# A change to a kernel

A Trainium2 kernel in raw Bass. Each change is traced through the code before it is run; then its result is given, and at the end why.

## The inputs

From the reference program:

~~~python
D_MODEL = 2048
BATCH = 1
SEQ = 256
DEPTH = 2
HEAD_DIM = 128
N_HEADS = D_MODEL // HEAD_DIM
N_HEADS_A = N_HEADS // 2
N_HEADS_B = N_HEADS - N_HEADS_A
N_HEADS_C = N_HEADS
DILATED_CONFIGS = ((128, 1), (512, 4), (2048, 16))
MOBA_BLOCK = 256
MOBA_TOPK = 3
MOBA_Q_CHUNK = 16
FOX_Q_BLOCK = 128
FORGET_BIAS_MEAN = 2.0
ROT_DIM = HEAD_DIM // 4
ROPE_THETA = 500000.0
MEM_TOKENS = 256
MEM_HEADS = 4
MEM_HEAD_DIM = 128
D_FF = ((8 * D_MODEL // 3 + 255) // 256) * 256
CONV_WIDTH = 3
RMS_EPS = 1e-6
N_EVEN = (DEPTH + 1) // 2
N_ODD = DEPTH // 2
kernel_name = "hybrid_dilated_moba_fox_trunk"
_drawn_inputs = setup_inputs
def setup_inputs(seed: int = 0) -> dict:
    key = jax.random.key(seed)
    ks = jax.random.split(key, 24)
    f32 = jnp.float32
    def nrm(k, shape, fan_in):
        return jax.random.normal(k, shape, f32) * (fan_in ** -0.5)
    def gain(k, shape):
        return 1.0 + 0.02 * jax.random.normal(k, shape, f32)
    w_ab = (N_HEADS_A + N_HEADS_B) * HEAD_DIM
    w_c = N_HEADS_C * HEAD_DIM
    w_m = MEM_HEADS * MEM_HEAD_DIM
    x = jax.random.normal(ks[0], (BATCH, SEQ, D_MODEL), f32)
    mem = jax.random.normal(ks[1], (BATCH, MEM_TOKENS, D_MODEL), f32)
    positions = (jax.random.randint(ks[2], (BATCH, 1), 0, 1024, dtype=jnp.int32)
                 + jnp.arange(SEQ, dtype=jnp.int32)[None, :])
    return {
        "x": x,
        "mem": mem,
        "positions": positions,
        "w_in_ab": nrm(ks[3], (N_EVEN, D_MODEL, 3 * w_ab), D_MODEL),
        "w_out_ab": nrm(ks[4], (N_EVEN, w_ab, D_MODEL), w_ab),
        "w_in_c": nrm(ks[5], (N_ODD, D_MODEL, 3 * w_c + N_HEADS_C), D_MODEL),
        "b_f": FORGET_BIAS_MEAN + 0.5 * jax.random.normal(ks[6], (N_ODD, N_HEADS_C), f32),
        "w_out_c": nrm(ks[7], (N_ODD, w_c, D_MODEL), w_c),
        "g_mix_pre": gain(ks[8], (DEPTH, D_MODEL)),
        "g_mix_post": gain(ks[9], (DEPTH, D_MODEL)),
        "g_mem_kv": gain(ks[10], (DEPTH, D_MODEL)),
        "g_mem_pre": gain(ks[11], (DEPTH, D_MODEL)),
        "g_mem_post": gain(ks[12], (DEPTH, D_MODEL)),
        "w_mq": nrm(ks[13], (DEPTH, D_MODEL, w_m), D_MODEL),
        "w_mk": nrm(ks[14], (DEPTH, D_MODEL, w_m), D_MODEL),
        "w_mv": nrm(ks[15], (DEPTH, D_MODEL, w_m), D_MODEL),
        "w_mo": nrm(ks[16], (DEPTH, w_m, D_MODEL), w_m),
        "g_ffn_pre": gain(ks[17], (DEPTH, D_MODEL)),
        "g_ffn_post": gain(ks[18], (DEPTH, D_MODEL)),
        "w_up": nrm(ks[19], (DEPTH, D_MODEL, 2 * D_FF), D_MODEL),
        "conv_w": nrm(ks[20], (DEPTH, CONV_WIDTH, 2 * D_FF), CONV_WIDTH),
        "conv_b": 0.02 * jax.random.normal(ks[21], (DEPTH, 2 * D_FF), f32),
        "w_down": nrm(ks[22], (DEPTH, D_FF, D_MODEL), D_FF),
    }
def setup_inputs(seed=0):
    import zlib
    import numpy as np
    out = dict(_drawn_inputs(seed))
    spreads = {}
    factors = {'g_mix_post': 2.809,
     'g_mem_pre': 3.643,
     'g_mem_post': 3.461,
     'g_ffn_pre': 3.033,
     'g_ffn_post': 4.301,
     'conv_b': 3.005}
    for name, (base, spread) in spreads.items():
        noise = np.random.default_rng([zlib.crc32(name.encode()), seed]).standard_normal(out[name].shape)
        drawn = base * np.exp(spread * noise) if base else spread * noise
        out[name] = __import__('jax').numpy.asarray(drawn.astype(out[name].dtype))
    for name, factor in factors.items():
        out[name] = (out[name] * factor).astype(out[name].dtype)
    return out
~~~

## The kernel

This version passes the check below. Parts that the changes do not touch are left out, as marked.

~~~python
from contextlib import ExitStack
import numpy as np
import concourse.bass as bass
from concourse import mybir
F32 = mybir.dt.float32
F32R = mybir.dt.float32r
I32 = mybir.dt.int32
ALU = mybir.AluOpType
ACT = mybir.ActivationFunctionType
AX = mybir.AxisListType
P = 128
D = 2048
SEQ = 256
HALF = 2
KT = D // P
HEADS = D // P
# ... lines 17 to 22 left out
SLAB_KT = 2
# ... lines 24 to 36 left out
SCALE = float(P) ** -0.5
# ... lines 38 to 41 left out
W0, W1 = P, SEQ
def layer_slabs():
    at, start = 0, {}
# ... lines 45 to 51 left out
def build(nc, x, mem, positions, w_in_ab, w_out_ab, w_in_c, b_f, w_out_c,
# ... lines 53 to 58 left out
    with ctx:
# ... lines 60 to 63 left out
        def place(name, shape, dtype=F32, at=None):
            size = 4 * int(np.prod(shape[1:]))
            offset = cursor[0] if at is None else at
            if at is None:
                cursor[0] += (size + 31) // 32 * 32
                assert cursor[0] <= base + ARENA, (name, cursor[0] - base, ARENA)
            return nc.alloc_sbuf_tensor_at(name, shape, dtype, offset=offset)
# ... lines 71 to 75 left out
        a_hl = place("a_hl", [P, KT, 2, SEQ], F32R)
        a_hi, a_lo = a_hl[:, :, 0, :], a_hl[:, :, 1, :]
        y_at = cursor[0]
        yg = place("yg", [P, HALF, D])
        u_stage = place("u_stage", [P, HALF, N], at=y_at)
        u_gate = place("u_gate", [P, 4, SEQ], at=y_at)
        u_val = place("u_val", [P, 4, SEQ], at=y_at + 4096)
        conv_gate = place("conv_gate", [P, 4, SEQ], at=y_at + 8192)
        conv_val = place("conv_val", [P, 4, SEQ], at=y_at + 12288)
# ... lines 85 to 87 left out
        big_at = cursor[0]
        hid_hi = place("hid_hi", [P, FF_KT, SEQ], F32R)
        hid_lo = place("hid_lo", [P, FF_KT, SEQ], F32R)
        KB = 1024
        qkT = place("qkT", [P, 2 * HEADS, SEQ], at=big_at)
        v_sb = place("v_sb", [P, HALF, D], at=big_at + 32 * KB)
        m_hi = place("m_hi", [P, KT, SEQ], F32R, at=big_at + 48 * KB)
        m_lo = place("m_lo", [P, KT, SEQ], F32R, at=big_at + 64 * KB)
# ... lines 96 to 102 stand in the diff
        mq_stage = place("mq_stage", [P, HALF, N], at=big_at + 12 * KB)
        mprob = place("mprob", [P, MEM_HEADS, 2 * SEQ], at=big_at + 16 * KB)
        mprobT = place("mprobT", [P, MEM_HEADS, 2 * SEQ], at=big_at + 24 * KB)
        qk_stage = place("qk_stage", [P, 2, HALF, N], at=y_at)
        rope_t = place("rope_t", [P, 4, HALF, 4, ROT_HALF], at=y_at + 8 * KB)
        ang = place("ang", [P, 6, HALF, ROT_HALF], at=y_at + 10 * KB + 512)
        pos_i = place("pos_i", [P, HALF], I32, at=y_at + 11 * KB + 512)
        pos_f = place("pos_f", [P, HALF], at=y_at + 11 * KB + 544)
        invf = place("invf", [P, ROT_HALF], at=y_at + 11 * KB + 576)
        mem_in = place("mem_in", [P, HALF, N], at=y_at + 12 * KB)
        mk_stage = place("mk_stage", [P, HALF, N], at=y_at + 12 * KB)
# ... lines 114 to 126 stand in the diff
        ident = place("ident", [P, P])
        gT = place("gT", [P, len(GAINS), LAYERS, KT])
# ... lines 129 to 135 stand in the diff
        acc = ctx.enter_context(nc.psum_tensor("acc", [P, 2, HALF, N], F32))
        tp = ctx.enter_context(nc.psum_tensor("tp", [P, 2, N], F32))
        aux = ctx.enter_context(nc.psum_tensor("aux", [P, 2, N], F32))
        made = {}
        def sem(name):
            if name not in made:
                made[name] = ctx.enter_context(nc.semaphore(name))
            return made[name]
        raw_landed = [sem(f"raw_landed_{i}") for i in range(RING)]
        hi_ready = sem("hi_ready")
        lo_ready = sem("lo_ready")
        slab_used = sem("slab_used")
        x_turned_landed = [sem(f"x_turned_landed_{kt}") for kt in range(SLAB_KT)]
        x_turned_landed += [sem(f"x_turned_landed_slab_{s}") for s in range(1, KT // SLAB_KT)]
        zeros_set = sem("zeros_set")
        warmed = sem("warmed")
        m_turned_landed = [sem(f"m_turned_landed_{m}") for m in range(KT // SLAB_KT)]
        x_landed = [sem(f"x_landed_{c}") for c in range(D_GROUPS)]
# ... lines 154 to 159 stand in the diff
        PER_LAYER = dict(
            xT=11, a_hi=22, a_lo=22, x_sq=8, xc=4, rstd=1, y_half=4, y_sq=8, yc=6, y_rstd=2, yg_done=8,
            g_landed_0=32, g_landed_1=32, x_new=16,
            qk_t=8, qk_ev_a=8, qk_ev_d=8, qk_st_a=8, qk_st_d=8, v_ev_a=4, v_ev_d=4,
            tables_landed=48, s=16, s_max=32, row_max=16, exp=32, recip=16, p=32, p_t=16,
# ... lines 165 to 169 left out
        def LS(layer, name):
            return sem(name)
        def LV(layer, name, value):
            return sem(name), value + layer * PER_LAYER.get(name, 0)
        def stat(row, a, b):
            return stats[:, row, a:b]
        NORM_STEPS = KT // SLAB_KT
# ... lines 177 to 196 left out
        for L in range(LAYERS):
# ... lines 198 to 203 left out
        def S(sub, name):
            return sem(f"{sub[0]}_{name}")
        def SV(sub, name, value):
            before = 0 if sub[0] == "mix" and name in ("x_new", "xT", "a_hi", "a_lo") else PER_LAYER.get(name, 0)
            return sem(f"{sub[0]}_{name}"), value + sub[1] * before
        def gain(sub, kt):
            return gT[:, PRE[sub[0]], sub[1], kt:kt + 1]
        def pair_heads(q):
            return (2 * q, 2 * q + 1) if 0 <= q < HEADS // 2 else ()
# ... lines 213 to 224 left out
        def _(sp):
            def slab(n, s, src):
                if not (isinstance(n, int) and n < RING):
                    sp.wait_ge(lo_ready, n - (RING - 1))
                sp.dma_start(raw[:, s], src.rearrange("(j p) n -> p j n", p=P)).then_inc(raw_landed[s], 16)
# ... lines 230 to 241 left out
            sp.dma_start(raw[:, 0, 0, :], w_in_ab[0][0:P, 0:N]).then_inc(first_w[0], 16)
            w_ins, w_outs = (w_in_ab[0], w_in_c[0]), (w_out_ab[0], w_out_c[0])
            for L in range(LAYERS):
# ... lines 245 to 247 left out
                for s in range(GS):
                    if L == 0 and s == 0:
                        sp.dma_start(raw[:, 0, 1, :], w_in[P:2 * P, 0:N]).then_inc(raw_landed[0], 16)
                        continue
                    slab(qkv + s, (qkv + s) % RING, w_in[s * SLAB_KT * P:(s + 1) * SLAB_KT * P, 0:N])
                if L:
                    sp.wait_ge(slab_used, n0)
# ... lines 255 to 261 stand in the diff
                groups(qkv + GS, w_in, [N], GS)
                if L == 0:
                    load_tables()
                pair = 2 * GS
# ... lines 266 to 273 left out
                if L:
                    sp.wait_ge(*LV(L, "qk_t", 8))
                    sp.dma_start(wf_raw[:], w_in[:, 3 * D:3 * D + HEADS].rearrange("(t p) n -> p t n", p=P))\
                        .then_inc(small, 16)
                    sp.dma_start(bf_sb[:], b_f[0].rearrange("(h o) -> h o", o=1)).then_inc(small, 16)
# ... lines 279 to 294 left out
            for h in range(HALF):
                for c in range(D_GROUPS):
                    sp.wait_ge(sem("final_x"), D_GROUPS * h + c + 1)
                    sp.dma_start(out[0, h * P:(h + 1) * P, c * N:(c + 1) * N], x_sb[:, h, c * N:(c + 1) * N])\
                        .then_inc(out_stored, 16)
            sp.wait_ge(out_stored, 16 * HALF * D_GROUPS)
        @block.scalar
        def _(act):
            def split(n, s):
# ... lines 304 to 306 left out
                act.activation(w_hi[:, s], raw[:, s], ACT.Copy).then_inc(hi_ready, 1)
# ... lines 308 to 320 left out
            def load_rope():
                act.dma_start(ident[:], identity).then_inc(ident_landed, 16)
# ... lines 323 to 332 left out
            def norm_hi(sub, i):
                act.wait_ge(*SV(sub, "xT", i + 1))
                for j in range(SLAB_KT):
                    bank, kt, cols = item_tile(sub, i, j)
                    act.activation(a_hi[:, kt, cols], bank, ACT.Copy, scale=gain(sub, kt)).then_inc(S(sub, "a_hi"), 1)
# ... lines 338 to 414 left out
            for L in range(LAYERS):
                n0 = L * LAYER_SLABS
                mix, mm, ffn = ("mix", L), ("mem", L), ("ffn", L)
                if L == 0:
                    act.dma_start(gT[:].rearrange("p a l k -> p (a l k)"), gains).then_inc(gains_landed, 16)
                    for kt in range(SLAB_KT):
                        act.dma_start(x_t[:, kt, :], x_turned[0, :, kt, :]).then_inc(x_turned_landed[kt], 16)
# ... lines 422 to 425 left out
                    act.activation(w_hi[:, 0, 0, :], raw[:, 0, 0, :], ACT.Copy).then_inc(first_w[1], 1)
                    act.wait_ge(gains_landed, 16)
                    act.wait_ge(x_turned_landed[0], 16)
                    act.activation(a_hi[:, 0, :], x_t[:, 0, :], ACT.Copy, scale=gain(SUBS[0], 0)).then_inc(first_a[0], 1)
                    act.wait_ge(raw_landed[0], 16)
                    act.activation(w_hi[:, 0, 1, :], raw[:, 0, 1, :], ACT.Copy).then_inc(hi_ready, 1)
                    act.wait_ge(x_turned_landed[1], 16)
                    act.activation(a_hi[:, 1, :], x_t[:, 1, :], ACT.Copy, scale=gain(SUBS[0], 1)).then_inc(first_a[0], 1)
# ... lines 434 to 457 left out
                def first_group(n):
                    for s in range(GS):
# ... lines 460 to 463 left out
                        if s == 3:
                            act.wait_ge(sem("angles"), 1)
                            act.activation(sin_t[:], ang[:, 4], ACT.Sin).then_inc(sem("tables"), 1)
                            act.activation(cos_t[:], ang[:, 5], ACT.Sin, bias=half_pi[:], scale=-1.0)\
                                .then_inc(sem("tables"), 1)
# ... lines 469 to 481 left out
                def v_evac(vg):
                    act.wait_ge(slab_used, n0 + PHASE["qkv"] + (9 + vg) * GS)
                    act.activation(v_sb[:, 0, vg * N:(vg + 1) * N], acc[:, vg % 2, 0, :], ACT.Copy,
                                   scale=stat(1, 0, 1)).then_inc(LS(L, "v_ev_a"), 1)
                def load_mem(c):
                    act.dma_start(mem_in[:], mem[0, :, c * N:(c + 1) * N].rearrange("(h p) n -> p h n", p=P))\
                        .then_inc(sem("mem_landed"), 16)
# ... lines 489 to 491 left out
                def mem_step(q):
# ... lines 493 to 499 left out
                    if r in (1, 2):
                        m = 2 * c + r - 1
                        act.wait_ge(m_turned_landed[m], 16 * (L + 1))
                        for j in range(SLAB_KT):
                            kt = SLAB_KT * m + j
                            act.activation(m_hi[:, kt, :], m_t[:, kt, :], ACT.Copy,
                                           scale=gT[:, 1, L, kt:kt + 1]).then_inc(LS(L, "m_hi"), 1)
                    if r == 2 and L == 0:
                        act.wait_ge(sem("mem_landed"), 16 * (c + 1))
                        for h in range(HALF):
                            square(mem_in[:, h, :], h, c, (0, 8), junk, sem("mem_sq"))
                        if c + 1 < D_GROUPS:
                            act.wait_ge(sem("mem_sq"), HALF * (c + 1))
                            load_mem(c + 1)
                for vg in range(4):
                    for s in range(GS):
                        if s == 0:
                            if vg == 0:
                                qk_evac(7, 1)
                            else:
                                v_evac(vg - 1)
# ... lines 521 to 528 stand in the diff
                            act.wait_ge(*LV(L, "fe", 1))
                            act.activation(fabs[:], fabs[:], ACT.Ln, bias=1.0).then_inc(LS(L, "fe"), 1)
                        mem_step((vg - 1) * GS + s)
                        ahead(n + (8 + vg) * GS + s)
                def o_hi(h):
                    act.wait_ge(*LV(L, "o_t", h + 1))
                    act.activation(a_hi[:, h, :], acc[:, 1, h % 2, 0:SEQ], ACT.Copy).then_inc(LS(L, "o_hi"), 1)
                def probs(h):
                    act.wait_ge(*LV(L, "row_max", h + 1))
                    o = 8 * (h % 4)
                    for t, (a, b) in enumerate(((0, W0), (W0, W0 + W1))):
                        act.activation(prob[:, h % 4, a:b], prob[:, h % 4, a:b], ACT.Exp,
                                       bias=stats[:, 2, o + 2 + t:o + 3 + t],
                                       accum_out=stats[:, 2, o + 4 + t:o + 5 + t]).then_inc(LS(L, "exp"), 1)
                def prob_store(h):
                    act.wait_ge(*LV(L, "p_t", h + 1))
# ... lines 545 to 555 stand in the diff
                def m_evac(n_done, par, dst, scale, done):
                    act.wait_ge(slab_used, n_done)
                    act.activation(dst[:, 0, :], acc[:, par, 0, :], ACT.Copy, scale=scale).then_inc(done, 1)
                n = n0 + PHASE["mk"]
# ... lines 560 to 565 stand in the diff
                        act.wait_ge(sem("m_rstd"), 1)
                        m_evac(n + GS, 0, mk_stage, stat(1, 2, 3), LS(L, "m_ev_a"))
                    ahead(n + s)
                def y_group(sub, g, s, slabs, n):
# ... lines 570 to 574 left out
                def m_store(k, dst):
                    act.wait_ge(*LV(L, "mqk_t", k + 1))
                    act.activation(dst[:, 0:2, :], aux[:, 0, :].rearrange("p (a b) -> p a b", a=2), ACT.Copy)\
# ... lines 578 to 601 left out
                def m_prob_store(h):
                    act.wait_ge(*LV(L, "mp_t", h + 1))
                    act.activation(mprobT[:, h, :], aux[:, h % 2, :], ACT.Copy).then_inc(LS(L, "mp_st"), 1)
# ... lines 605 to 617 left out
                act.activation(mv_sb[:, 0, :], acc[:, 1, 0, :], ACT.Copy, scale=stat(1, 2, 3)).then_inc(LS(L, "m_ev_a"), 1)
                for h in range(MEM_HEADS):
                    act.wait_ge(*LV(L, "mo_t", h + 1))
                    act.activation(a_hi[:, h, :], m_out(h), ACT.Copy).then_inc(LS(L, "mo_hi"), 1)
# ... lines 622 to 630 left out
                def u_evac():
                    act.wait_ge(slab_used, n0 + PHASE["up"] + GS)
                    act.activation(u_stage[:, 0, :], acc[:, 0, 0, :], ACT.Copy, scale=stat(1, 0, 1))\
                        .then_inc(LS(L, "u_ev_a"), 1)
                def u_copy(G, dst, par):
                    act.wait_ge(slab_used, G * GS + (n0 + PHASE["up"] + GS))
                    if not (isinstance(G, int) and G < 2):
                        act.wait_ge(*LV(L, "conv_done", (G - 1) * 8))
                    for k in range(2):
                        act.activation(dst[:, 2 * k:2 * k + 2, :], u_half(par, k, 1), ACT.Copy)\
# ... lines 641 to 647 stand in the diff
                    if not (isinstance(i, int) and i == 0):
                        act.wait_ge(*LV(L, "hid_lo", i))
                    for j in range(4):
                        c = i * 4 + (j + par * FF_KT)
# ... lines 652 to 658 left out
                def hid_hi_part(i):
                    act.wait_ge(*LV(L, "prod", i + 1))
                    act.activation(hid_hi[:, bass.ds(i * 4, 4), :], conv_val[:], ACT.Copy).then_inc(LS(L, "hid_hi"), 1)
# ... lines 662 to 700 left out
        def _(dve):
            def split(n, s):
                dve.wait_ge(hi_ready, n + 1)
                dve.tensor_tensor(w_lo[:, s], raw[:, s], w_hi[:, s].bitcast(F32), ALU.subtract).then_inc(lo_ready, 1)
# ... lines 705 to 708 left out
            def add_y(before, h, x0, width, done):
# ... lines 710 to 712 left out
                dve.scalar_tensor_tensor(out=xs, in0=yg[:, h, x0:x0 + width], scalar=stat(1, 4 + h, 5 + h),
                                         in1=xs, op0=ALU.mult, op1=ALU.add).then_inc(done, 1)
# ... lines 715 to 719 left out
            def first_lo(a, b):
                if b == KT:
                    dve.wait_ge(warmed, 1)
                for kt in range(a, b):
                    dve.wait_ge(first_a[0], kt + 1)
# ... lines 725 to 727 left out
            def norm_lo(sub, i):
                dve.wait_ge(*SV(sub, "a_hi", SLAB_KT * (i + 1)))
                for j in range(SLAB_KT):
                    bank, kt, cols = item_tile(sub, i, j)
                    dve.scalar_tensor_tensor(out=a_lo[:, kt, cols], in0=bank, scalar=gain(sub, kt),
                                             in1=a_hi[:, kt, cols].bitcast(F32),
                                             op0=ALU.mult, op1=ALU.subtract).then_inc(S(sub, "a_lo"), 1)
# ... lines 735 to 739 left out
            def angles():
# ... lines 741 to 747 left out
                chain = sem("angle_steps")
# ... lines 749 to 765 left out
                dve.tensor_tensor(ang[:, 5], ang[:, 2], ang[:, 4], ALU.max).then_inc(sem("angles"), 1)
# ... lines 767 to 812 left out
            dve.memset(a_lo[:, KT - 1, :].bitcast(F32), 0.0).then_inc(zeros_set, 1)
            dve.memset(minus_half[:], -0.5).then_inc(sem("consts"), 1)
            dve.memset(half_pi[:], float(np.pi / 2)).then_inc(sem("consts"), 1)
            for L in range(LAYERS):
# ... lines 817 to 832 left out
                def qk_evac(G, par):
# ... lines 834 to 839 left out
                    if L == 0:
                        if isinstance(G, int) and G == 0:
                            dve.wait_ge(sem("tables"), 2)
# ... lines 843 to 846 left out
                        for h in range(HALF):
                            c = cos_t[:, h:h + 1, :].to_broadcast([P, 4, ROT_HALF])
                            sn = sin_t[:, h:h + 1, :].to_broadcast([P, 4, ROT_HALF])
                            for k, (r, f) in enumerate(((r1, c), (r2, sn), (r2, c), (r1, sn))):
                                dve.tensor_tensor(rope_t[:, k, h], r[:, h], f, ALU.mult).then_inc(LS(L, "rope"), 1)
                        dve.wait_ge(*LV(L, "rope", G * 10 + 8))
                        dve.tensor_tensor(r1, rope_t[:, 0], rope_t[:, 1], ALU.subtract).then_inc(LS(L, "rope"), 1)
                        dve.tensor_tensor(r2, rope_t[:, 2], rope_t[:, 3], ALU.add).then_inc(LS(L, "rope"), 1)
# ... lines 855 to 880 left out
                def v_evac(vg):
                    dve.wait_ge(slab_used, n0 + PHASE["qkv"] + (9 + vg) * GS)
                    dve.tensor_scalar(v_sb[:, 1, vg * N:(vg + 1) * N], acc[:, vg % 2, 1, :], stat(1, 1, 2), None,
                                      ALU.mult).then_inc(LS(L, "v_ev_d"), 1)
                def mem_step(q):
                    if 0 <= q < 4 * D_GROUPS and q % 4 in (1, 2):
                        m = 2 * (q // 4) + q % 4 - 1
                        dve.wait_ge(*LV(L, "m_hi", SLAB_KT * (m + 1)))
                        for j in range(SLAB_KT):
                            kt = SLAB_KT * m + j
                            dve.scalar_tensor_tensor(out=m_lo[:, kt, :], in0=m_t[:, kt, :],
                                                     scalar=gT[:, 1, L, kt:kt + 1], in1=m_hi[:, kt, :].bitcast(F32),
                                                     op0=ALU.mult, op1=ALU.subtract).then_inc(LS(L, "m_lo"), 1)
                for vg in range(4):
                    for s in range(GS):
                        if s == 0:
                            if vg == 0:
                                qk_evac(7, 1)
                            else:
                                v_evac(vg - 1)
                        if s == 4 and vg == 0:
# ... lines 902 to 951 stand in the diff
                    dve.tensor_scalar(stats[:, 2, o + 2:o + 4], stats[:, 2, o:o + 2], -1.0, None, ALU.mult)\
                        .then_inc(LS(L, "row_max"), 1)
                def normalise(h):
                    o = 8 * (h % 4)
# ... lines 956 to 958 left out
                    for t, (a, b) in enumerate(((0, W0), (W0, W0 + W1))):
                        dve.tensor_scalar(prob[:, h % 4, a:b], prob[:, h % 4, a:b],
                                          stats[:, 2, o + 6 + t:o + 7 + t], None, ALU.mult)\
                            .then_inc(LS(L, "p"), 1)
                def o_lo(h):
                    dve.wait_ge(*LV(L, "o_hi", h + 1))
                    dve.tensor_tensor(a_lo[:, h, :], acc[:, 1, h % 2, 0:SEQ], a_hi[:, h, :].bitcast(F32),
                                      ALU.subtract).then_inc(LS(L, "o_lo"), 1)
                def attend_first(q):
                    for h in pair_heads(q):
# ... lines 969 to 974 left out
                def m_evac(n_done, par, dst, scale, done):
                    dve.wait_ge(slab_used, n_done)
                    dve.tensor_scalar(dst[:, 1, :], acc[:, par, 1, :], scale, None, ALU.mult).then_inc(done, 1)
                n = n0 + PHASE["mk"]
                for s in range(GS):
# ... lines 980 to 983 left out
                    if s == GS - 1:
                        dve.wait_ge(sem("m_rstd"), 1)
# ... lines 986 to 1055 left out
                def row_store():
                    dve.wait_ge(*LV(L, "row_mm", 1))
                    dve.tensor_copy(rstd_row[:, 0, :], tp[:, 0, 0:SEQ]).then_inc(LS(L, "row_st"), 1)
                def u_add(G, dst, par):
                    for k in range(2):
                        d = dst[:, 2 * k:2 * k + 2, :]
                        dve.wait_ge(*LV(L, "u_cp", G * 2 + (k - 1)))
                        dve.tensor_tensor(d, u_half(par, k, 0), d, ALU.add).then_inc(LS(L, "u_sum"), 1)
# ... lines 1064 to 1086 left out
                def val_tail(i, q):
# ... lines 1088 to 1093 left out
                    if q == 4:
                        dve.wait_ge(*LV(L, "silu", i + 1))
                        dve.wait_ge(*LV(L, "conv_done", i * 16 + 16))
                        dve.tensor_tensor(conv_val[:], conv_gate[:], conv_val[:], ALU.mult).then_inc(LS(L, "prod"), 1)
# ... lines 1098 to 1139 left out
            for h in range(HALF):
                y_gain(SUBS[-1], 3, h)
                for c in range(D_GROUPS):
                    add_y(SUBS[-1], h, c * N, N, sem("final_x"))
        @block.gpsimd
        def _(pool):
# ... lines 1146 to 1148 left out
            def rstd(layer, row, at, to, chain, done):
                g = [two((row, at + 2 * c)) for c in range(D_GROUPS)]
                t = [two((1, 16 + 2 * k)) for k in range(3)]
                pool.tensor_tensor(t[0](), g[0](), g[1](), ALU.add).then_inc(chain, 1)
                pool.wait_ge(chain, 4 * layer + 1)
                pool.tensor_tensor(t[1](), t[0](), g[2](), ALU.add).then_inc(chain, 1)
                pool.wait_ge(chain, 4 * layer + 2)
                pool.tensor_tensor(t[0](), t[1](), g[3](), ALU.add).then_inc(chain, 1)
                pool.wait_ge(chain, 4 * layer + 3)
                pool.tensor_scalar(t[2](), t[0](), EPS, None, ALU.add).then_inc(chain, 1)
                pool.wait_ge(chain, 4 * layer + 4)
                pool.tensor_tensor(two((1, to))(), t[2](), minus_half[:], ALU.pow).then_inc(done, 1)
            def y_rstd(sub):
# ... lines 1162 to 1165 left out
                pool.tensor_tensor(t[0](), g[0](), g[1](), ALU.add).then_inc(chain, 1)
                pool.wait_ge(chain, c0 + 1)
                pool.tensor_scalar(t[1](), t[0](), EPS, None, ALU.add).then_inc(chain, 1)
                pool.wait_ge(chain, c0 + 2)
                for h in range(HALF):
                    pool.wait_ge(*SV(sub, "y_sq", y_count(sub, 2, h)))
                    pool.tensor_tensor(t[2](h), t[1](h), g[2](h), ALU.add).then_inc(chain, 1)
                    pool.wait_ge(chain, c0 + 3 + 2 * h)
                    pool.wait_ge(*SV(sub, "y_sq", y_count(sub, 3, h)))
                    pool.tensor_tensor(t[3](h), t[2](h), g[3](h), ALU.add).then_inc(chain, 1)
                    pool.wait_ge(chain, c0 + 4 + 2 * h)
                    pool.tensor_tensor(two((1, 4))(h), t[3](h), minus_half[:, 0:1], ALU.pow)\
                        .then_inc(S(sub, "y_rstd"), 1)
# ... lines 1179 to 1190 stand in the diff
                x_rstd(("ffn", L))
                y_rstd(("ffn", L))
        @block.tensor
        def _(pe):
# ... lines 1195 to 1198 left out
            def tile_products(h, slot, par, j, kt, kts, hi, lo, ready=None):
# ... lines 1200 to 1203 left out
                pe.matmul(o, hi[:, kt, rows], w_hi[:, slot, j, :], start=(kt == 0), stop=False)
                pe.matmul(o, hi[:, kt, rows], w_lo[:, slot, j, :], start=False, stop=False)
                return pe.matmul(o, lo[:, kt, rows], w_hi[:, slot, j, :], start=False, stop=(kt == kts - 1))
# ... lines 1207 to 1211 left out
            def slab_turned(n, slot, par, k0):
                pe.wait_ge(lo_ready, n + 1)
                def wide():
                    for j in range(SLAB_KT):
                        kt = k0 + j
# ... lines 1217 to 1221 left out
                def narrow():
                    for j in range(SLAB_KT):
                        kt = k0 + j
# ... lines 1225 to 1242 left out
            def norm_turn(sub, i):
                s, hs = item(sub, i)
                pe.wait_ge(*SV(sub, "x_new", added(sub, i)))
                if i >= 4:
                    pe.wait_ge(*SV(sub, "a_lo", SLAB_KT * (i - 3)))
                for j in range(SLAB_KT):
                    to, kt, _ = item_tile(sub, i, j)
# ... lines 1250 to 1315 left out
            for L in range(LAYERS):
# ... lines 1317 to 1335 left out
                def qk_group(G, par, n, turn=3):
                    qk_free(G)
                    for s in range(GS):
                        if s == turn:
                            qk_turn(G - 1, 1 - par)
                        slab(n + s, s % RING, par, SLAB_KT * s, KT, a_hi, a_lo)
# ... lines 1342 to 1347 left out
                for vg in range(4):
                    if vg < 2:
                        qk_free(8 + vg)
                    else:
                        pe.wait_ge(*LV(L, "v_ev_a", vg - 1))
                        pe.wait_ge(*LV(L, "v_ev_d", vg - 1))
                    for s in range(GS):
# ... lines 1355 to 1366 stand in the diff
                                                 start=True, stop=True)
                            last.then_inc(LS(L, "fg_mm"), 1)
                        slab(n + (8 + vg) * GS + s, s % RING, vg % 2, SLAB_KT * s, KT, a_hi, a_lo)
                def slots(h):
                    if L:
                        return h, HEADS + h
                    q = (h // 8) * 16 + h % 8
# ... lines 1374 to 1389 stand in the diff
                    if h >= 2:
                        pe.wait_ge(*LV(L, "p_st", h - 1))
                    for k in range(3):
                        last = pe.transpose(aux[:, h % 2, k * P:(k + 1) * P], prob[:, h % 4, k * P:(k + 1) * P], ident[:])
# ... lines 1394 to 1409 left out
                pe.wait_ge(*LV(L, "m_lo", KT))
# ... lines 1411 to 1424 left out
                for g in range(D_GROUPS):
                    y_free(mix, g)
                    for s in range(GS):
                        if g == 0:
# ... lines 1429 to 1435 left out
                            if s == 3:
                                pe.wait_ge(*LV(L, "p_st", HEADS))
# ... lines 1438 to 1561 left out
    return (np.eye(P, dtype=np.float32), np.tile(inv_freq.astype(np.float32), (P, 1)), pair(plain), pair(more))
# ... lines 1563 to 1577 left out
def kernel(**inputs):
# ... lines 1579 to 1585 left out
    for name, a in named:
        arrays[f"in_{name}"] = a
        args.append(nc.dram_tensor(f"in_{name}", a.shape, mybir.dt.from_np(a.dtype), kind="ExternalInput").ap())
# ... lines 1589 to 1592 left out
~~~

## The check

Each version is built for the chip and then run in the instruction-level simulator with its race detector on. The run must end, and the outputs must be finite and agree with the reference within bounds. A version can fail by a data race, a semaphore race, a deadlock, NaN or inf, wrong values, a read of memory that it has not written, or a refusal by the build. The simulator fills memory that was never written with NaN and refuses most reads of bytes that still belong to an earlier tile. The race detector takes semaphore waits and drains, with what follows from them, as order. Queue order serves between TensorE's matmuls and transposes, except in the row-tile case below; on another engine it does not order a compute instruction's write after an earlier compute instruction's read, whatever the distance. It also counts as data races, when nothing orders them, two engines on one PSUM bank and 32-partition quadrant, reads included; two matmuls from different row tiles of one tiling mode into one bank and quadrant; and two Pool instructions in which different Q7 cores both read or both write the same 16 partitions, the cores being counted from each operand's start partition. A wait on an engine's compute instruction covers its earlier compute instructions. Most reads of SBUF or PSUM bytes last written under another tensor's name are refused, padding included.

## Change 1, to the kernel above

~~~diff
--- before.py
+++ after.py
@@ -96,7 +96,7 @@
         masks = place("masks", [P, 2, W0 + W1], at=big_at + 80 * KB)
         x_t = place("x_t", [P, KT, SEQ], at=big_at + 48 * KB)
         m_t = place("m_t", [P, KT, SEQ], at=big_at + 64 * KB)
-        fb = place("fb", [P, SEQ], F32R, at=big_at + 85 * KB)
+        fox_mask = [masks[:, 1, :], place("fox_mask_1", [P, W0 + W1], at=big_at + 83 * KB)]
         mkT = place("mkT", [P, MEM_HEADS, SEQ], at=big_at)
         mqT = place("mqT", [P, MEM_HEADS, SEQ], at=big_at + 4 * KB)
         mv_sb = place("mv_sb", [P, HALF, N], at=big_at + 8 * KB)
@@ -114,13 +114,16 @@
         prob = place("prob", [P, 4, W0 + W1], at=y_at)
         probT = place("probT", [P, 2, W0 + W1], at=y_at + 6 * KB)
         wf_raw = place("wf_raw", [P, KT, HEADS], at=y_at)
-        wf_hi = place("wf_hi", [P, KT, HEADS], F32R, at=y_at + 1 * KB)
-        wf_lo = place("wf_lo", [P, KT, HEADS], F32R, at=y_at + 2 * KB)
+        wf = place("wf", [P, KT, 3 * HEADS], F32R, at=y_at + 8 * KB)
+        wf_hi, wf_gap, wf_lo = (wf[:, :, k * HEADS:(k + 1) * HEADS] for k in range(3))
+        fox_row = [place(f"fox_row_{k}", [P, SEQ], at=y_at + (9 + k) * KB) for k in range(3)]
+        fox_row.append(place("fox_row_3", [P, SEQ], at=big_at + 85 * KB))
         fz = place("fz", [HEADS, SEQ], at=y_at + 3 * KB)
         fneg = place("fneg", [HEADS, SEQ], at=y_at + 4 * KB)
         fabs = place("fabs", [HEADS, SEQ], at=y_at + 5 * KB)
         fones = place("fones", [HEADS, SEQ], at=y_at + 6 * KB)
         fbias = place("fbias", [HEADS, SEQ], at=y_at + 7 * KB)
+        fsum = place("fsum", [HEADS, SEQ], at=y_at + 2 * KB)
         bf_sb = place("bf_sb", [HEADS, 1], at=y_at + 11 * KB + 256)
         junk = place("junk", [P, N], at=big_at + 86 * KB)
         junk_ffn = place("junk_ffn", [P, N], at=a_at)
@@ -129,7 +132,6 @@
         convT = place("convT", [P, CW + 1, FF_TILES])
         cos_t = place("cos_t", [P, HALF, ROT_HALF])
         sin_t = place("sin_t", [P, HALF, ROT_HALF])
-        sel = place("sel", [P, HEADS], F32R)
         minus_half = place("minus_half", [P, HALF])
         half_pi = place("half_pi", [P, 1])
         stats = place("stats", [P, 4, 32])
@@ -154,6 +156,7 @@
         ident_landed = sem("ident_landed")
         gains_landed = sem("gains_landed")
         angles_landed = sem("angles_landed")
+        fox_row_landed = [sem(f"fox_row_landed_{k}") for k in range(4)]
         first_w = [sem("first_w_landed"), sem("first_w_hi"), sem("first_w_lo")]
         first_a = [sem("first_a_hi"), sem("first_a_lo")]
         out_stored = sem("out_stored")
@@ -255,7 +258,8 @@
                 small = LS(L, "tables_landed")
                 def load_tables():
                     sp.dma_start(masks[:, 0, :], causal_mask).then_inc(small, 16)
-                    sp.dma_start(masks[:, 1, :], dilated_mask).then_inc(small, 16)
+                    if L == 0:
+                        sp.dma_start(masks[:, 1, :], dilated_mask).then_inc(small, 16)
                     sp.dma_start(convT[:].rearrange("p t c -> p (t c)"), conv[L]).then_inc(small, 16)
                 if L:
                     load_tables()
@@ -521,8 +525,8 @@
                         if s == 4 and vg == 0:
                             qk_store(7)
                         if L and vg == 1 and s == 2:
-                            act.wait_ge(*LV(L, "tables_landed", 16 * 5))
-                            act.activation(wf_hi[:], wf_raw[:], ACT.Copy).then_inc(LS(L, "wf_hi"), 1)
+                            act.wait_ge(*LV(L, "tables_landed", 16 * 4))
+                            act.activation(wf_hi, wf_raw[:], ACT.Copy).then_inc(LS(L, "wf_hi"), 1)
                         if L and vg == 2 and s == 4:
                             act.wait_ge(*LV(L, "fg", 3))
                             act.activation(fabs[:], fabs[:], ACT.Exp, scale=-1.0).then_inc(LS(L, "fe"), 1)
@@ -545,11 +549,21 @@
                     if h >= 2:
                         act.wait_ge(*LV(L, "o_t", h - 1))
                     act.activation(probT[:, h % 2, :], aux[:, h % 2, 0:W0 + W1], ACT.Copy).then_inc(LS(L, "p_st"), 1)
+                def fox_load(h):
+                    if h == 0:
+                        act.wait_ge(sem("fbias"), 1)
+                    if h >= 4:
+                        act.wait_ge(sem("fox_masked"), 2 * (h - 3))
+                    act.dma_start(fox_row[h % 4][:], fbias[h:h + 1, :].to_broadcast([P, SEQ]))\
+                        .then_inc(fox_row_landed[h % 4], 16)
                 def attend_first(q):
                     for h in pair_heads(q - 2):
                         o_hi(h)
                     for h in pair_heads(q):
                         probs(h)
+                    if L:
+                        for h in pair_heads(q + 2):
+                            fox_load(h)
                 def attend_last(q):
                     for h in pair_heads(q - 1):
                         prob_store(h)
@@ -560,6 +574,9 @@
                 for s in range(GS):
                     if s == 0:
                         v_evac(3)
+                        if L:
+                            for h in range(4):
+                                fox_load(h)
                     attend_first(s)
                     attend_last(s)
                     if s == GS - 1:
@@ -641,7 +658,7 @@
                             .then_inc(LS(L, "u_cp"), 1)
                 def conv_tap(G, src, dst, par, i):
                     if isinstance(G, int) and G == 0:
-                        act.wait_ge(*LV(L, "tables_landed", 16 * (5 if L else 3)))
+                        act.wait_ge(*LV(L, "tables_landed", 16 * (4 if L else 3)))
                         act.wait_ge(*LV(L, "u_t", 1))
                     else:
                         act.wait_ge(*LV(L, "u_done", G))
@@ -902,50 +919,51 @@
                             qk_store(7)
                         if L and vg == 1 and s == 2:
                             dve.wait_ge(*LV(L, "wf_hi", 1))
-                            dve.tensor_tensor(wf_lo[:], wf_raw[:], wf_hi[:].bitcast(F32), ALU.subtract)\
+                            dve.memset(wf_gap.bitcast(F32), 0.0).then_inc(LS(L, "wf_lo"), 1)
+                            dve.tensor_tensor(wf_lo, wf_raw[:], wf_hi.bitcast(F32), ALU.subtract)\
                                 .then_inc(LS(L, "wf_lo"), 1)
                         if L and vg == 1 and s == 6:
-                            fg = LS(L, "fg")
+                            fg, st = LS(L, "fg"), LS(L, "fg_st")
                             dve.wait_ge(*LV(L, "fg_mm", 1))
-                            dve.tensor_copy(fabs[:], aux[0:HEADS, 1, 0:SEQ]).then_inc(LS(L, "fg_st"), 1)
-                            dve.wait_ge(*LV(L, "fg_st", 1))
-                            dve.tensor_tensor(fones[:], aux[0:HEADS, 0, 0:SEQ], fabs[:], ALU.mult).then_inc(LS(L, "fg_st"), 1)
-                            dve.wait_ge(*LV(L, "fg_st", 2))
-                            dve.tensor_scalar(fz[:], fones[:], bf_sb[:], None, ALU.add).then_inc(fg, 1)
-                            dve.tensor_scalar(fneg[:], fones[:], bf_sb[:], 0.0, ALU.add, ALU.min).then_inc(fg, 1)
+                            dve.tensor_copy(fz[:], aux[0:HEADS, 0, SEQ:2 * SEQ]).then_inc(st, 1)
+                            dve.tensor_copy(fneg[:], aux[32:32 + HEADS, 0, 0:SEQ]).then_inc(st, 1)
+                            dve.tensor_copy(fabs[:], aux[0:HEADS, 1, 0:SEQ]).then_inc(st, 1)
+                            dve.wait_ge(st, 2)
+                            dve.tensor_tensor(fsum[:], fz[:], fneg[:], ALU.add).then_inc(st, 1)
+                            dve.wait_ge(st, 4)
+                            dve.tensor_tensor(fones[:], aux[0:HEADS, 0, 0:SEQ], fsum[:], ALU.add).then_inc(st, 1)
+                        if L and vg == 1 and s == 7:
+                            dve.wait_ge(st, 5)
+                            dve.tensor_tensor(fsum[:], fones[:], fabs[:], ALU.mult).then_inc(st, 1)
+                            dve.wait_ge(st, 6)
+                            dve.tensor_scalar(fz[:], fsum[:], bf_sb[:], None, ALU.add).then_inc(fg, 1)
+                            dve.tensor_scalar(fneg[:], fsum[:], bf_sb[:], 0.0, ALU.add, ALU.min).then_inc(fg, 1)
                             dve.wait_ge(fg, 2)
                             dve.scalar_tensor_tensor(out=fabs[:], in0=fneg[:], scalar=-2.0, in1=fz[:],
                                                      op0=ALU.mult, op1=ALU.add).then_inc(fg, 1)
-                            dve.memset(fones[:], 1.0).then_inc(LS(L, "fg_st"), 1)
-                            dve.memset(fb[:].bitcast(F32), 0.0).then_inc(LS(L, "fg_st"), 1)
-                            dve.tensor_tensor(sel[:], ident[:, 0:HEADS], ident[:, 32:32 + HEADS], ALU.add)\
-                                .then_inc(LS(L, "fg_st"), 1)
+                            dve.memset(fones[:], 1.0).then_inc(st, 1)
                         if L and vg == 3 and s == 1:
-                            fg = LS(L, "fg")
                             dve.wait_ge(*LV(L, "fe", 2))
                             dve.tensor_tensor(fz[:], fabs[:], fneg[:], ALU.subtract).then_inc(fg, 1)
                             dve.wait_ge(fg, 4)
-                            dve.wait_ge(*LV(L, "fg_st", 5))
+                            dve.wait_ge(st, 7)
                             dve.tensor_tensor_scan(fneg[:], fones[:], fz[:], 0.0, ALU.mult, ALU.add).then_inc(fg, 1)
                             dve.wait_ge(fg, 5)
-                            dve.tensor_scalar(fbias[:], fneg[:], 1.0 / SCALE, None, ALU.mult).then_inc(fg, 1)
-                            dve.wait_ge(fg, 6)
-                            dve.tensor_copy(fb[0:HEADS, :], fbias[:]).then_inc(fg, 1)
-                            dve.wait_ge(fg, 7)
-                            dve.tensor_tensor(fb[32:32 + HEADS, :], fbias[:], fb[0:HEADS, :].bitcast(F32), ALU.subtract)\
-                                .then_inc(LS(L, "fbias"), 1)
+                            dve.tensor_scalar(fbias[:], fneg[:], 1.0 / SCALE, None, ALU.mult).then_inc(LS(L, "fbias"), 1)
                         mem_step((vg - 1) * GS + s)
                         ahead(n + (8 + vg) * GS + s)
                 def scores(h):
-                    mask = 1 if (L == 0 and h < HEADS // 2) else 0
+                    mask = fox_mask[h % 2] if L else masks[:, 1 if h < HEADS // 2 else 0, :]
                     if h == 0:
-                        dve.wait_ge(*LV(L, "tables_landed", 16 * (5 if L else 3)))
+                        dve.wait_ge(*LV(L, "tables_landed", 16 * (4 if L else 3)))
+                    if L:
+                        dve.wait_ge(sem("fox_masked"), 2 * (h + 1))
                     if h >= 4:
                         dve.wait_ge(*LV(L, "p_t", h - 3))
                     dve.wait_ge(*LV(L, "s", h + 1))
                     o = 8 * (h % 4)
                     for t, (a, b) in enumerate(((0, W0), (W0, W0 + W1))):
-                        dve.tensor_tensor_reduce(prob[:, h % 4, a:b], tp[:, h % 2, a:b], masks[:, mask, a:b],
+                        dve.tensor_tensor_reduce(prob[:, h % 4, a:b], tp[:, h % 2, a:b], mask[:, a:b],
                                                  SCALE, 3.0 * MASKED, ALU.add, ALU.max,
                                                  stats[:, 2, o + t:o + t + 1]).then_inc(LS(L, "s_max"), 1)
                     dve.wait_ge(*LV(L, "s_max", 2 * (h + 1)))
@@ -1179,12 +1197,23 @@
             def x_rstd(sub):
                 pool.wait_ge(*SV(sub, "x_sq", HALF * 4))
                 rstd(sub[1], 0, 0, 0, S(sub, "xc"), S(sub, "rstd"))
+            def fox_masks(L):
+                pool.wait_ge(*LV(L, "tables_landed", 16 * 4))
+                for h in range(HEADS):
+                    pool.wait_ge(fox_row_landed[h % 4], 16 * (h // 4 + 1))
+                    if h >= 2:
+                        pool.wait_ge(*LV(L, "s_max", 2 * (h - 1)))
+                    for a, b in ((0, W0), (W0, W0 + W1)):
+                        pool.tensor_tensor(fox_mask[h % 2][:, a:b], masks[:, 0, a:b], fox_row[h % 4][:, 0:b - a], ALU.add)\
+                            .then_inc(sem("fox_masked"), 1)
             pool.wait_ge(sem("consts"), 2)
             for L in range(LAYERS):
                 x_rstd(("mix", L))
                 if L == 0:
                     pool.wait_ge(sem("mem_sq"), HALF * 4)
                     rstd(0, 0, 8, 2, sem("mc"), sem("m_rstd"))
+                if L:
+                    fox_masks(L)
                 y_rstd(("mix", L))
                 x_rstd(("mem", L))
                 y_rstd(("mem", L))
@@ -1355,12 +1384,10 @@
                         if s == 3 and vg == 0:
                             qk_turn(7, 1)
                         if L and vg == 1 and s == 4:
-                            pe.wait_ge(*LV(L, "wf_lo", 1))
-                            o = aux[0:HEADS, 0, 0:SEQ]
+                            pe.wait_ge(*LV(L, "wf_lo", 2))
                             for kt in range(KT):
-                                pe.matmul(o, wf_hi[:, kt, :], a_hi[:, kt, :], start=(kt == 0), stop=False)
-                                pe.matmul(o, wf_lo[:, kt, :], a_hi[:, kt, :], start=False, stop=False)
-                                pe.matmul(o, wf_hi[:, kt, :], a_lo[:, kt, :], start=False, stop=(kt == KT - 1))
+                                pe.matmul(aux[0:3 * HEADS, 0, :], wf[:, kt, :], a_hl[:, kt].rearrange("p a b -> p (a b)"),
+                                          start=(kt == 0), stop=(kt == KT - 1))
                             for h in range(HALF):
                                 last = pe.matmul(aux[0:HEADS, 1, h * P:(h + 1) * P],
                                                  stat(1, h, h + 1).to_broadcast([P, HEADS]), ident[:],
@@ -1374,16 +1401,11 @@
                     return q, q + 8
                 def scores(h):
                     q, k = slots(h)
-                    if h == 0 and L:
-                        pe.wait_ge(*LV(L, "fbias", 1))
                     if h >= 2:
                         pe.wait_ge(*LV(L, "s_max", 2 * (h - 1)))
                     for t, (a, b) in enumerate(((0, W0), (W0, W0 + W1))):
                         o = tp[:, h % 2, a:b]
-                        last = pe.matmul(o, qkT[:, q, t * P:(t + 1) * P], qkT[:, k, 0:b - a], start=True, stop=(L == 0))
-                        if L:
-                            last = pe.matmul(o, sel[:, h:h + 1].to_broadcast([P, P]), fb[:, 0:b - a],
-                                             start=False, stop=True)
+                        last = pe.matmul(o, qkT[:, q, t * P:(t + 1) * P], qkT[:, k, 0:b - a], start=True, stop=True)
                     last.then_inc(LS(L, "s"), 1)
                 def turn_probs(h):
                     pe.wait_ge(*LV(L, "p", 2 * (h + 1)))
~~~

### Trace

1. Inventory, in diff order.
 - `fb` goes; `fox_mask` is `masks[:, 1, :]` plus `fox_mask_1` at big_at+83 KB.
 - `wf` [128,16,48] replaces the two weight tensors; `fox_row_0..2` at y_at+9/10/11 KB, `fox_row_3` at big_at+85 KB; `fsum` at y_at+2 KB. `sel` goes.
 - Four semaphores `fox_row_landed_k`.
 - sp: the dilated mask is loaded only for L=0.
 - act: `tables_landed` becomes 16*4 for L=1; `wf_hi` becomes a view.
 - act: `fox_load` broadcasts `fbias[h:h+1, :]` by DMA, in `attend_first` and at s==0 of mk; `conv_tap` takes the new count.
 - dve: gap memset, gate sum from three PSUM reads, `fbias` as last result, `scores` with a mask per head.
 - pool: `fox_masks`, incrementing `fox_masked`.
 - pe: one gate matmul per kt into aux bank 0; the `sel`/`fb` matmul and the `fbias` wait go.

2. Table count. In L=1 sp increments `tables_landed` for causal mask, conv, wf_raw and bf_sb: 4 × 16 = 64 beyond layer 0's 48. All three changed L=1 waits, and pool's, say 16*4. The count closes.

3. Gate matmul. `wf[:, kt, :]` is [128,48]; the moving operand is 2×256 = 512 float32r columns, output `aux[0:48, 0, :]` is 2048 bytes, exactly one bank. Rows 0:16 hold hi·hi and hi·lo, rows 32:48 hold lo·hi. Rows 16:32 come from `wf_gap`, zeroed by the memset. The memset and `wf_lo` give 2 increments, and pe waits for `wf_lo` 2. All three views lie under the name `wf`. Legal and written.

4. Gate arithmetic. `st` counts: fz 1, fneg 2, fabs 3, fsum 4, fones 5, product 6, memset 7. Waits 2, 4, 5, 6 and 7 each cover the producer. `fsum` is rewritten by the product only after fones has completed (5). `fg`: 1, 2, 3, then 4, 5; the wait for 6 and 7 is gone with its increments. `fbias` increments once. dve starts at partition 32 of PSUM and writes partition 0; each copy has one PSUM input. Closed.

5. Placement in the big region. masks take 80 to 83 KB, `fox_mask_1` 1536 bytes from 83 KB, `fox_row_3` 85 to 86 KB, `junk` starts at 86 KB. No overlap. Pool writes both column ranges 0:128 and 128:384 of each mask before dve reads it, behind `fox_masked` 2*(h+1).

6. Placement in the y region, in bytes from y_at. `prob` is 4×1536 = 6144: 0 to 6 KB. `probT` is 2×1536 = 3072: slot 0 is 6144 to 7680, slot 1 is 7680 to 9216. `wf` 8192 to 11264. Rows start at 9216, just past probT. `fox_row_2` starts at 11264 and covers `bf_sb` at 11520, whose last read precedes `fbias`. The loads over `wf` follow the gate matmuls through fg_mm and fbias. Fine. `fbias` is at 7168 to 8192, on partitions 0 to 15: it lies in probT slot 0 (7168 to 7680) and slot 1 (7680 to 8192). Before the change `fbias` was read only by dve ahead of the attention. Now a DMA reads it during the attention. Does each such read end before probT is written?

7. Loads by hand. mk, s=0: `fox_load(0..3)`; then attend_first(0) loads heads 4 and 5 after `fox_masked` 2 and 4; attend_last(0) stores nothing, since pair_heads(-1) is empty. s=1: probs(2), probs(3), then fox_load(6) after `fox_masked` 6 and fox_load(7) after 8. attend_last(1) then runs `prob_store(0)`: waits `p_t` 1, and writes `probT[:, 0, :]` on all partitions, bytes 6144 to 7680.

8. Question: is head 7's DMA read of `fbias` finished by then? It sits on the act queue, but here that does not order its data movement before `prob_store(0)`, and act issues no further DMA between the two, so the order has to come from its completion semaphore `fox_row_landed[3]`; the Trainium skill's DMA page says the ordering an author has is the completion semaphore. The only wait on that semaphore printed is pool's, and the first that covers head 7's load is at head 7, with 32. `prob_store(0)` waits for `p_t` 1, which follows from head 0's scores, exp and normalise; none of these waits for head 7's row. act does not wait for `fox_masked` 16 before the store either. The DMA read of bytes 7168 to 7680 of partition 7 and the act write to the same bytes are unordered. Same for heads 6 (`fox_masked` 14), and `prob_store(1)` covers the second half of each row.

9. Later loads. s=2: fox_load(8) reads row 8 of `fbias`, whose bytes were last written as `probT`. That would be a refused read, and wrong bias otherwise, but it comes after step 8's store. With 16 heads this recurs for heads 8 to 15.

10. Circular waits? fox_load(7) needs `fox_masked` 8, pool head 3, which needs `s_max` 4, head 1 on dve; that needs masks 0 and 1 only. fox_load(8) needs 10: pool head 4, `s_max` 6, dve head 2 in trip 1. No cycle. Row slot reuse: fox_load(4) waits for head 0's two adds. Mask reuse: pool head h waits for `s_max` 2*(h-1), head h-2's two reductions. Both close. The adds read and write from partition 0 upward, so each Q7 core keeps its own 16 partitions.

11. Weighing. Build-time rules met by the new operands show no fault, and the gate path is sound. The earliest fault is the unordered pair fox_load(6)/(7) against `prob_store(0)`, present on every schedule because no wait links them. The read of overwritten `fbias` at head 8 is equally certain, but is issued later on the same queue. A data race is the forecast, with the refused read as runner-up.

Verdict before the run: it fails with a data race (chance of passing: 3 in 100).

### Result

The version was refused by the build.

~~~text
ValueError: Cannot broadcast partition dimension for SBTensorHandle or PSumTensorHandle
  line 1612, in kernel: build(nc, *args, out)
  line 305, in build: @block.scalar
  line 579, in _: fox_load(h)
  line 557, in fox_load: act.dma_start(fox_row[h % 4][:], fbias[h:h + 1, :].to_broadcast([P, SEQ]))\
~~~

## Trying a fix

The message is raised at line 557, inside fox_load(h) called at line 579, while the scalar block of line 305 is built. `fbias[h:h + 1, :].to_broadcast([P, SEQ])` asks one SBUF partition to serve 128 destination partitions; the refusal is of a broadcast partition dimension on an SBUF handle. The change added this line. The repair supplies each row from a source whose leading dimension is not a partition, so `fbias` is stored once in DRAM and every row is broadcast from there. This also serves step 8: direct loads for later heads would still read `fbias` at y_at+7 KB when `prob_store(0)` and `prob_store(1)` overwrite it. One store before head 0, with its completion waited for on act, ends all reads of the SBUF copy before either store. No other printed DMA broadcasts an SBUF partition.

~~~diff
--- before.py
+++ after.py
@@ -119,4 +119,5 @@
         fox_row = [place(f"fox_row_{k}", [P, SEQ], at=y_at + (9 + k) * KB) for k in range(3)]
         fox_row.append(place("fox_row_3", [P, SEQ], at=big_at + 85 * KB))
+        fbias_rows = nc.dram_tensor("fbias_rows", [HEADS, SEQ], F32, kind="Internal").ap()
         fz = place("fz", [HEADS, SEQ], at=y_at + 3 * KB)
         fneg = place("fneg", [HEADS, SEQ], at=y_at + 4 * KB)
@@ -553,7 +554,9 @@
                     if h == 0:
                         act.wait_ge(sem("fbias"), 1)
+                        act.dma_start(fbias_rows, fbias[:]).then_inc(sem("fbias_stored"), 16)
+                        act.wait_ge(sem("fbias_stored"), 16)
                     if h >= 4:
                         act.wait_ge(sem("fox_masked"), 2 * (h - 3))
-                    act.dma_start(fox_row[h % 4][:], fbias[h:h + 1, :].to_broadcast([P, SEQ]))\
+                    act.dma_start(fox_row[h % 4][:], fbias_rows[h:h + 1, :].to_broadcast([P, SEQ]))\
                         .then_inc(fox_row_landed[h % 4], 16)
                 def attend_first(q):
~~~

The broadcast now repeats a DRAM row, and act waits for 16 on `fbias_stored` before any row load, so the rows are written and `fbias` is free before `probT` is. Row slots still reopen after `fox_masked`. The wait adds no cycle, since dve produces `fbias` without a head. The risks are the form of the DRAM declaration, one more semaphore, and an unseen conflict in left-out code, perhaps over aux partitions 32 to 47. A pass is more likely than not. Chance of passing: 77 in 100.

The patched version passed the check.

The run confirms that the build accepts the row broadcast from DRAM and that the check passes with one awaited store, though the patched version was not run on a chip. It cures both the refusal and the reads of `fbias` under `probT`.

## Why change 1 failed

The rule comes from the message: a slice of an SBUF or PSUM tensor may repeat along a free dim, but not along its partition dim, and a DMA source is no exception. Before the change the spread over partitions was done by TensorE: `sel[:, h:h + 1].to_broadcast([P, P])` kept its P partitions, repeated a free dim, and the matmul with `fb` put the head's row on every output partition.

On a chip. The build refuses this version, so no program exists and nothing reaches a chip.

The trace in hindsight. Step 1 noted that `fox_load` "broadcasts `fbias[h:h + 1, :]` by DMA" and no later step tested the operand. Step 11 then declared that "Build-time rules met by the new operands show no fault", though only the gate operands had been checked. Two other printed uses, `stat(1, h, h + 1).to_broadcast([P, HEADS])` and `cos_t[:, h:h + 1, :].to_broadcast([P, 4, ROT_HALF])`, keep P partitions and repeat a free dim.

Step 11 also called the pair fox_load(6)/(7) against `prob_store(0)` the earliest fault and forecast a data race; the refusal at the first `fox_load` comes before any run. The race of steps 7 and 8 and the overwritten read of step 9 were therefore never run. Their byte ranges hold, and no printed wait links the loads of heads 6 and 7 to `prob_store(0)`. Steps 8 and 11 missed that heads 4 and 5, loaded earlier, are exposed in the same way: before that store the highest printed wait of act on `fox_masked` is for 8, which covers the rows of heads 0 to 3 only. The patched version has neither, since one awaited DMA is the last read of `fbias` and comes before the stores to `probT` on act.

To carry over. When a change adds `to_broadcast` on an SBUF tensor, compare dim 0 before and after: a slice of one partition widened to P is refused by the builder, even as a DMA source, while a DRAM row can be repeated.
